# A change to a kernel

A Trainium2 kernel in raw Bass for eight cores. Each change is traced through the code before it is run; then its result is given, and at the end why.

## The inputs

From the reference program:

~~~python
D_MODEL = 1024
BATCH = 1
SEQ = 1024
DEPTH = 2
DEC_BATCH = 8
DEC_SEQ = 4
PAST_LEN = 2048
PAGE_SIZE = 128
D_MIX = D_MODEL
D_A = D_MIX // 2
HEAD_A = 64
N_HEADS_A = D_A // HEAD_A
LORA_W = 64
LORA_A = 64
LORA_G = 128
D_A_PROJ = 3 * D_A + LORA_W + LORA_A + LORA_G
SPLITS_A = (D_A, 2 * D_A, 3 * D_A, 3 * D_A + LORA_W, 3 * D_A + LORA_W + LORA_A)
D_B = D_MIX - D_A
S5_GROUP = 16
N_GROUPS_B = D_B // S5_GROUP
S5_STATE = 64
D_IN_AB = D_A_PROJ + D_B
HEAD_C = 128
HALF_C = HEAD_C // 2
N_HEADS_C = D_MIX // HEAD_C
SCALE_C = HALF_C ** -0.5
Q_BLOCK = 128
D_FF = 4 * D_MODEL
RMS_EPS = 1e-6
GN_EPS = 64e-5
DECAY_SCALE = math.exp(-0.5)
LAMBDA_INIT = 0.8 - 0.6 * math.exp(-0.3 * 1)
NEG_INF = -1e30
F32 = jnp.float32
kernel_name = 'hybrid_rwkv7_s5_diffattn_decoder_step'
~~~

The reference program's inputs, by name, type and shape, before any split over the cores:

~~~text
x_prompt: float32 [1, 1024, 1024]
x_sample: float32 [8, 4, 1024]
state_shift: float32 [8, 1792]
state_wkv: float32 [8, 8, 64, 64]
state_ssm_re: float32 [8, 32, 64]
state_ssm_im: float32 [8, 32, 64]
cache_k: float32 [160, 128, 8, 128]
cache_v: float32 [160, 128, 8, 128]
page_table: int32 [8, 16]
c_prompt: float32 [1, 1024]
c_sample: float32 [8, 1024]
norm_mix: float32 [2, 1024]
norm_mlp: float32 [2, 1024]
norm_f: float32 [1024]
w_ada: float32 [2, 1024, 6144]
b_ada: float32 [2, 6144]
w_out: float32 [2, 1024, 1024]
w_up: float32 [2, 1024, 4096]
w_down: float32 [2, 4096, 1024]
w_in_ab: float32 [1024, 2304]
rwkv_mu: float32 [1792]
rwkv_w0: float32 [512]
rwkv_w_up: float32 [64, 512]
rwkv_a0: float32 [512]
rwkv_a_up: float32 [64, 512]
rwkv_g_up: float32 [128, 512]
rwkv_k_k: float32 [512]
rwkv_k_a: float32 [512]
rwkv_r_k: float32 [8, 64]
rwkv_lnx_w: float32 [512]
rwkv_lnx_b: float32 [512]
s5_lam_re: float32 [32, 64]
s5_lam_im: float32 [32, 64]
s5_log_dt: float32 [32]
s5_b_re: float32 [32, 64, 16]
s5_b_im: float32 [32, 64, 16]
s5_c_re: float32 [32, 16, 64]
s5_c_im: float32 [32, 16, 64]
s5_d: float32 [32, 16]
s5_w_glu: float32 [512, 512]
s5_b_glu: float32 [512]
diff_w_qkv: float32 [1024, 3072]
diff_lq1: float32 [64]
diff_lk1: float32 [64]
diff_lq2: float32 [64]
diff_lk2: float32 [64]
diff_subln: float32 [128]
~~~

## The kernel

This version passes the check below. Parts that the changes do not touch are left out, as marked.

~~~python
import math
from contextlib import ExitStack
import numpy as np
import concourse.bass as bass
from concourse import mybir
F32 = mybir.dt.float32
I32 = mybir.dt.int32
F32R = mybir.dt.float32r
ALU = mybir.AluOpType
ACT = mybir.ActivationFunctionType
AX = mybir.AxisListType
P = 128
D = 1024
KT = D // P
CORES = 8
TP, NB, TS = 1024, 1, 4
NS = NB * TS
T = TP + NS
ND = NB + 1
# ... lines 20 to 29 left out
N_G, G_CH = 32, 16
# ... lines 31 to 34 left out
UW = P + 2 * NB
# ... lines 36 to 46 left out
for _name, _rows in (("norm_mix", 16), ("norm_mlp", 16), ("norm_f", 8), ("rwkv_mu", 14), ("rwkv_w0", 4),
                     ("rwkv_a0", 4), ("rwkv_k_k", 4), ("rwkv_k_a", 4), ("rwkv_r_k", 4), ("rwkv_lnx_w", 4),
                     ("rwkv_lnx_b", 4), ("s5_b_glu", 4), ("diff_subln", 1)):
    VEC[_name] = (sum(n for _, n in VEC.values()), _rows)
N_VEC = sum(n for _, n in VEC.values())
SH_M, SC_M, G_M, SH_F, SC_F, G_F = range(0, 48, 8)
N_ADA, ADA_FIRST = 48, 8
ADA_PAIR, ADA_S5_FIRST, ADA_S5_LAST = 6, 5, 3
ADA_S5 = range(N_ADA - ADA_S5_FIRST - ADA_S5_LAST, N_ADA)
AT_IN = ADA_FIRST
AT_U0 = AT_IN + 1 + 2 * N_PAIR + ADA_S5[0] - ADA_FIRST
AT_U = (AT_U0, AT_U0 + 3)
AT_ADA_S5 = [AT_U0 + 1, AT_U0 + 2] + [AT_U0 + 4 + i for i in range(len(ADA_S5) - 2)]
# ... lines 60 to 68 left out
def ada_batch(j):
    first = ADA_FIRST + j * ADA_PAIR
    return range(first, first + ADA_PAIR if j < N_PAIR - 1 else ADA_S5[0])
# ... lines 72 to 80 left out
def at_ada(n):
    if n in ADA_S5:
        return AT_ADA_S5[n - ADA_S5[0]]
    return n if n < ADA_FIRST else AT["ada", n]
# ... lines 85 to 95 left out
    before = [i for i in range(n) if slot_of(i) == slot_of(n)]
    last = before[-1] if before else None
    if n >= SPLIT_END and last < AT_OUT[0]:
        last = SPLIT_END - 1
    return last
def weight_stream(w):
# ... lines 102 to 118 left out
    u, late = dense(w_in, 0, 1792, 2), [ada[n] for n in ADA_S5]
# ... lines 120 to 125 left out
KIND = {step: kind for kind, steps in {
    "start": "step masks gain keep consts cond_sig silu vecs_turned cond_turned condT lam_dots lam_exps xin_turned xin_copied "
             "mod_sums mod_copied mod_turned mod_biased",
# ... lines 129 to 142 left out
    "s5": "scanned paired perm_made shift_turned shout_ready u_done u_copied s5_turned crow_turned crow_copied ut_turned ut_copied toeplitz by_used etx_turned rotated tm_made us_turned us_saved ut_zero "
          "etx_copied ety_turned ety_copied left h_states y_done gelu_done y_turned y_copied s5_states_turned "
          "sfin_rows d_rows dt_exp angles s5_funcs powers input_powers glu_sig glu_used",
# ... lines 146 to 151 left out
class Ledger:
# ... lines 153 to 159 left out
    def sig(self, engine, *steps, by=1):
        name = f"{engine}_{KIND.get(steps[0][0], steps[0][0])}"
# ... lines 162 to 165 left out
    def when(self, *step):
        if self.known is None:
            return self.sem("first_build"), 1
        name, value = self.known[step]
        return self.sem(name), value
    def own(self, engine, step):
        name = f"{engine}_{KIND.get(step[0], step[0])}"
# ... lines 173 to 191 left out
S5_ROWS = ("LOGDT", "LI", "DT", "AR", "AI", "MAG8", "FR", "FI", "C1", "S1", "A4R", "A4I", "P8C", "P8S", "LR", "DC",
           "TH", "W1", "W2", "W3", "W4")
U64, UI64, U16, NUI64, L16, L32, L64 = range(7)
U4, UI4, U4B, NUI4, L4 = range(5)
U_HALF = L8 + 1
U_UNITS = 2 * U_HALF
# ... lines 198 to 204 stand in the diff
N_HALF, HALF_SLOTS, PREP_LEAD, N_PREP = N_PAIR * TP // HW, 4 * TILE_LAG, 12, 10
POST = dict(zip((7, 8, 9, 10, 11, 19, 20, 21, 22, 23),
                ("mean", "center", "square", "var", "spread", "log", "exp", "norm", "gate", "out")))
POST_LAST = dict(enumerate(POST.values(), 7))
S_TM, S_D2, S_D4, S_D8, S_F, S_L1, S_L2, S_M1, S_M2, S_XY, S_ZQ, S_C0, S_C1 = range(N_STAGE)
N16 = N_PAIR * TS
# ... lines 211 to 230 left out
        first, last = (period * j if j else -PREP_LEAD), period * (j + 1) - 2 * ADA_PAIR - 1
# ... lines 232 to 246 left out
    bank, before, last, u = {}, {}, {6: None, 7: None}, 0
# ... lines 248 to 257 left out
def unit_free(unit):
    if unit is None:
        return ("mod_biased", ADA_FIRST - 1)
    return ("mod_biased", unit[1]) if unit[0] == "ada" else ("z_copied" if unit[0] == "z" else "lwa_made", unit[1], unit[2])
# ... lines 262 to 269 left out
class Memory:
    def __init__(self, nc, ctx):
# ... lines 272 to 292 left out
        self.ident, self.mean1, self.bd1 = (sb(n, [P, P]) for n in ("ident", "mean1", "bd1"))
# ... lines 294 to 302 left out
        self.shiftT = sb("shiftT", [P, ZT, NB])
# ... lines 304 to 308 left out
        self.core = sb("core_sb", [P, 1 + CORES])
# ... lines 310 to 314 left out
        self.banks = ctx.enter_context(nc.psum_tensor("banks", [P, 8, 512], F32))
# ... lines 316 to 319 left out
        self.srows = h[0:NB, 2048:2048 + ZT * P]
# ... lines 321 to 335 left out
        self.S, self.S1 = r.take(C64), r.take(C64)
# ... lines 337 to 344 left out
        self.Am, self.RN, self.SQo, self.RV = (r.take(HW) for _ in range(4))
# ... lines 346 to 355 left out
        self.few_lc, self.few_e2, self.few_sq, self.few_rk, self.few_rn, self.few_kn, self.few_bon, self.few_qo, self.few_rv = (
            r.take(N16) for _ in range(9))
# ... lines 358 to 363 left out
        self.few_kr, self.few_ka, self.few_kb = (r.take(2, N16) for _ in range(3))
# ... lines 365 to 376 left out
        self.few_s, self.few_s1, self.few_tt = (r.take(N_PAIR, C64) for _ in range(3))
# ... lines 378 to 380 left out
        self.U = r.take(N_G, L8, G_CH)
        r = Region(work, WORK)
        self.UsA = r.take(N_G, TS, G_CH, parts=NB)
        self.Us4 = r.take(N_G * G_CH, parts=NS)
        self.PWR, self.PWI = r.take(N_G, L8), r.take(N_G, L8)
        self.RPR, self.RPI = r.take(N_G, L8 - 1), r.take(N_G, L8 - 1)
        self.EC, self.ES = r.take(N_G, 17), r.take(N_G, 17)
        self.FC, self.FS = r.take(N_G, 8), r.take(N_G, 8)
# ... lines 389 to 391 left out
        self.BX, self.BY, self.CX, self.CY = (r.take(N_G, G_CH) for _ in range(4))
        r.at = BIG
        self.s5rows = r.take(3, P)
        self.c = {name: r.take(N_G) for name in S5_ROWS}
        assert lora_at <= BIG and BIG + 3 * P + N_G <= lora_at + T
        self.h0 = r.take(2, NB, N_G)
        self.h4, self.hfin = r.take(NB, N_G), r.take(N_G)
        self.rows2 = r.take(4, P)
        self.Hs = r.take(8, NC8 + 1)
        self.us = r.take(2, N_G)
# ... lines 402 to 413 left out
        self.UT = [r.take(8, UW), work[:, 8 * P:8 * P + 8 * UW].rearrange("p (g c) -> p g c", g=8)]
        self.q1, self.carry = r.take(8, G_CH), r.take(8, P)
        self.ETx, self.Tm = r.take(8, P), r.take(8, P)
        self.Yq = work[:, 0:8 * P].rearrange("p (j c) -> p j c", j=8)
        self.Yqs = r.take(4, P, parts=NB)
        r = Region(self.mbuf[:, 4 * T:8 * T], 4 * T)
        self.ETy, self.G1, self.q3 = (r.take(8, P) for _ in range(3))
# ... lines 421 to 452 left out
        self.g_m, self.g_f, self.gn, self.sf = (r.take(KT, TO) for _ in range(4))
# ... lines 454 to 483 left out
        led = Ledger(nc, ctx, known)
# ... lines 485 to 492 left out
def sync_program(nc, block, led, m, a, o):
    sig, when = led.sig, led.when
    @block.sync
    def _(sp):
        stream = weight_stream(a)
        def weights(first, last):
            for n in range(first, last):
# ... lines 500 to 505 left out
                for src, c0, cols in stream[n]:
                    kt = src.shape[0] // P
                    dst = m.slot(n)[:, at:at + kt * cols].rearrange("p (k c) -> p k c", k=kt)
                    sp.dma_start(dst, src[:, c0:c0 + cols].rearrange("(k p) c -> p k c", p=P)) \
                      .then_inc(*sig(f"slot{slot_of(n)}", ("weights_in", n), by=16))
# ... lines 511 to 525 left out
def gpsimd_program(nc, block, led, m, a, o):
    sig, when = led.sig, led.when
    @block.gpsimd
    def _(pool):
# ... lines 530 to 538 left out
        do(nc.gpsimd.memset(m.ident[:, :], 0.0))
        sel(m.ident[:, :], ALU.not_equal, 0, [[-1, P]], 1, fill=1.0)
# ... lines 541 to 574 left out
        dma(m.c["LOGDT"], a["s5_log_dt"].rearrange("(o g) -> o g", o=1).to_broadcast([P, N_G]), ("s5_rows_in",))
# ... lines 576 to 602 left out
        for v, (x, y) in enumerate((("re", "im"), ("im", "re"))):
            k = 8 + v
            pool.wait_ge(*when("crow_turned", k - 4))
            for h, src in enumerate((x, y)):
                pool.dma_start(m.rows2[0:N_G, k % 4, 64 * h:64 * h + 64], a[f"state_ssm_{src}"][0]) \
# ... lines 608 to 611 left out
        for i, who in enumerate(("s", "p")):
            pool.wait_ge(*when("sfin_rows", i))
            for h, n in enumerate(("re", "im")):
                dma(o[f"{who}_ssm_{n}"][0], m.s5rows[0:N_G, i, 64 * h:64 * h + 64], ("s5_out",))
# ... lines 616 to 655 left out
def tensor_program(nc, block, led, m):
    sig, when = led.sig, led.when
    banks = m.banks
    @block.tensor
    def _(pe):
        def mm(out, lhsT, rhs, start=True, stop=True):
            return nc.tensor.matmul(out, lhsT, rhs, start=start, stop=stop)
        def tr(out, in_):
            k = in_.shape[0]
            return nc.tensor.transpose(out, in_, m.ident[0:k, 0:k])
# ... lines 666 to 719 left out
        def dense_tiles(n0, items, src, ready=None):
            for n in range(n0, n0 + items):
                pe.wait_ge(*when("weights_in", n))
# ... lines 723 to 728 left out
        tr(banks[:, 0, 0:N_VEC], m.vrows[0:N_VEC, :])
        tr(banks[:, 0, 128:224], m.brows)
        for k in range(ZT):
            last = tr(banks[:, 2, k * NB:k * NB + NB], m.srows[:, k * P:k * P + P])
        last.then_inc(*sig("pe", ("vecs_turned",)))
        pe.wait_ge(*when("silu"))
        for k in range(KT):
            last = tr(banks[:, 1, k * ND:k * ND + ND], m.crows[:, k * P:k * P + P])
        last.then_inc(*sig("pe", ("cond_turned",)))
        for i, (t0, n) in enumerate(TILES):
            pe.wait_ge(*when("xin", i))
            for half in range(2):
                if i:
                    pe.wait_ge(*when("xin_copied", i - 1, half))
                for q in range(4):
                    k = half * 4 + q
                    last = tr(banks[:, 6 + half, q * P:q * P + n], m.yrow[0:n, i % 8, k * P:k * P + P])
                last.then_inc(*sig("pe", ("xin_turned", i, half)))
        def strip_sums(n, bank):
            for k in range(KT):
                s = slice(32 * (k % 4), 32 * (k % 4) + 32)
                ins = mm(banks[s, bank, 0:256], m.condT[:, k, :], m.wblock(at_ada(n))[:, k, :], k < 4, k >= 4)
            ins.then_inc(*sig("pe", ("mod_sums", n), ("weights_used", at_ada(n))))
        def strip_turn(n, bank):
            pe.wait_ge(*when("mod_copied", n))
            for h in range(2):
                last = mm(banks[:, bank, 256 + h * 16:256 + h * 16 + ND], m.modrow[:, h * P:h * P + P], m.pick[:, :])
            last.then_inc(*sig("pe", ("mod_turned", n)))
        def modulation(first, last):
            for n in range(first, last + 1):
                if n == first and n:
                    pe.wait_ge(*when("mod_biased", n - 1))
                elif n >= first + 2:
                    pe.wait_ge(*when("mod_biased" if n >= first + 3 else "mod_copied", n - 3 if n >= first + 3 else n - 2))
                if n < last:
                    pe.wait_ge(*when("weights_in", at_ada(n)))
                    strip_sums(n, 6 + n % 2)
                if n > first:
                    strip_turn(n - 1, 6 + n % 2)
# ... lines 768 to 781 left out
        def fill(steps):
            for kind, x, n, k in steps:
                unit = fill_unit(kind, x, n)
                bank = BANK[unit]
                if kind == "turn":
                    strip_turn(x, bank)
                elif kind == "ada":
                    pe.wait_ge(*when("weights_in", at_ada(x)))
                    pe.wait_ge(*when(*unit_free(BEFORE[unit])))
                    strip_sums(x, bank)
# ... lines 792 to 795 left out
                else:
                    zi, (t0, t1) = n // 3, CHUNKS[n % 3]
                    item = AT["v" if zi == 2 else "rk", x]
                    if k == 0:
                        pe.wait_ge(*when("weights_in", item))
# ... lines 801 to 805 left out
        def ada(batch):
            for n in batch:
                pe.wait_ge(*when("weights_in", at_ada(n)))
                pe.wait_ge(*when("mod_biased", n - 2 if n > batch[0] else n - 1))
                strip_sums(n, 6 + n % 2)
                if n > batch[0]:
                    strip_turn(n - 1, 6 + (n - 1) % 2)
            strip_turn(batch[-1], 6 + batch[-1] % 2)
# ... lines 814 to 818 left out
        def z_tile(n):
            item, at = ((AT_IN, n * P), (AT["rk", 0], (n - 2) * 1024), (AT["v", 0], 0))[(n >= 2) + (n == 4)]
            w = m.wblock(item)[:, :, at:at + P] if n < 2 else m.wblock(item, P, at)
            if n in (0, 2, 4):
                pe.wait_ge(*when("weights_in", item))
# ... lines 824 to 831 left out
        def u_unit(i):
            half, q = U_ORDER[i]
            n = AT_U[half]
            if i % U_HALF == 0:
                pe.wait_ge(*when("weights_in", n))
# ... lines 837 to 845 left out
        for s, old, new, prep, post, step in slots():
            for tile in (old, new):
                if tile:
                    tensor_rwkv_stage(pe, led, m, mm, tr, *tile)
            tensor_rwkv_around(pe, led, m, mm, prep, post)
            if step is not None:
                tensor_few(pe, led, m, mm, tr, step)
# ... lines 853 to 856 left out
        pe.wait_ge(*when("mod_biased", ada_batch(N_PAIR - 1)[-1]))
        for r in range(3):
            last = tr(banks[:, 6, r * 32:r * 32 + 32], m.s5rows[0:32, r, :])
        last.then_inc(*sig("pe", ("s5_turned",)))
        pe.wait_ge(*when("few_out_copied"))
        for j in range(N_PAIR):
            last = tr(banks[0:C64, 7, j * P:j * P + P], m.SF[:, j, :])
        last.then_inc(*sig("pe", ("states_turned",)))
        for i in range(len(U_IN_POST), U_UNITS):
            u_unit(i)
            if i == U_SHIFT:
# ... lines 868 to 870 left out
                for k in range(ZT):
                    last = tr(banks[0:ND, 4 + k // 4, (k % 4) * P:(k % 4) * P + P], m.lastz[:, k, :])
                last.then_inc(*sig("pe", ("shift_turned",)))
            if U_CROW <= i < U_CROW + 10:
                k = i - U_CROW
                pe.wait_ge(*when("crow_in", k))
                pe.wait_ge(*(when("crow_copied", k - 2) if k >= 2 else when("shout_ready")))
                n_rows = P if k < 8 else N_G
                tr(banks[:, 4 + k % 2, 0:n_rows], m.rows2[0:n_rows, k % 4, :]).then_inc(*sig("pe", ("crow_turned", k)))
            if i - 1 in U_ADA:
                n = ADA_S5[U_ADA.index(i - 1)]
                strip_turn(n, 6 + n % 2)
            if i in U_ADA:
                n = ADA_S5[U_ADA.index(i)]
                pe.wait_ge(*when("weights_in", at_ada(n)))
                pe.wait_ge(*(when("mod_biased", n - 2) if n - 2 in ADA_S5 else when("shout_ready")))
# ... lines 887 to 899 stand in the diff
        for part in range(3):
            pe.wait_ge(*when("y_copied", 3, part))
        pe.wait_ge(*when("weights_in", AT_GLU))
        for ft in range(4):
# ... lines 904 to 915 stand in the diff
        def up(g):
            hid = [x[:, 2 * (g % 2):2 * (g % 2) + 2, :] for x in (m.mhi, m.mlo)]
            split_item(up_item(g), 2, KT, m.hhi, m.hlo, norm_steps(0, 1) if g == 0 else None)
            return hid
        def down(g):
            i = 2 * (g % 2)
# ... lines 922 to 951 left out
        def own_items(n0, items, src, ready):
            for n in range(n0, n0 + items):
                i = n_own[0]
                n_own[0] += 1
                pe.wait_ge(*when("weights_in", n))
# ... lines 957 to 974 left out
        for h in range(KT):
            tr(banks[:, 4 + h // 4, (h % 4) * P:(h % 4) * P + P], m.kown[:, h, 0:OWN])
        for h in range(KT):
            last = tr(banks[0:NS, 6 + h // 4, (h % 4) * P:(h % 4) * P + P], m.kown[:, h, OWN:TO])
# ... lines 979 to 981 left out
        for s in range(H_C + 2):
# ... lines 983 to 991 left out
            for c in range(2):
# ... lines 993 to 995 left out
                if c == 0:
# ... lines 997 to 999 left out
                    for kb in range(8):
                        last = tr(banks[:, 4 + kb // 4, (kb % 4) * P:(kb % 4) * P + P],
# ... lines 1002 to 1010 left out
        tensor_sample_attention(pe, led, m, mm, tr)
# ... lines 1012 to 1023 left out
        for h in range(KT):
            tr(banks[:, h // 4, (h % 4) * P:(h % 4) * P + P], m.ho[:, h, 0:OWN])
        for h in range(KT):
            last = tr(banks[0:NS, 2 + h // 4, (h % 4) * P:(h % 4) * P + P], m.ho[:, h, OWN:TO])
        last.then_inc(*sig("pe", ("y_turned_rows",)))
def tensor_rwkv_stage(pe, led, m, mm, tr, g, stage):
    sig, when = led.sig, led.when
    j, _, cols = place(g)
    banks, p = m.banks, g % 2
# ... lines 1033 to 1036 left out
    us = (2 * p, 2 * p + 1)
    HALF = (slice(0, C64), slice(C64, P))
    units = [(h, ch) for h in range(2) for ch in range(2)]
    def cell(bank, ch, i, n=1):
# ... lines 1041 to 1053 left out
    elif stage == S_D2:
# ... lines 1055 to 1061 left out
        for i, src in enumerate((KA[:, 0, own], KA[:, 1, own], m.Z[:, j % 2, 2, cols], KR0[:, own])):
            last = tr(banks[:, a, i * P:i * P + P], src)
        last.then_inc(*sig("pe", ("tm_turned", g)))
    elif stage == S_D4:
# ... lines 1066 to 1068 left out
        for h, u in enumerate(us):
# ... lines 1070 to 1076 left out
    elif stage == S_D8:
        pe.wait_ge(*when("d4_copied", g))
        pe.wait_ge(*when("d4_copied_t", g))
        for h, u in enumerate(us):
# ... lines 1081 to 1085 left out
    elif stage == S_F:
# ... lines 1087 to 1089 left out
        for h, u in enumerate(us):
# ... lines 1091 to 1095 left out
    elif stage in (S_L1, S_M1):
# ... lines 1097 to 1100 left out
        for h, u in enumerate(us):
# ... lines 1102 to 1106 left out
    elif stage in (S_L2, S_M2):
# ... lines 1108 to 1110 left out
        for h, u in enumerate(us):
# ... lines 1112 to 1114 left out
    elif stage == S_XY:
        pe.wait_ge(*when("f_level", g, 2))
        pe.wait_ge(*when("rhs_ready", g))
        for h, u in enumerate(us):
# ... lines 1119 to 1141 left out
        bank, k = (a, b)[ch], g % N_TILE
# ... lines 1143 to 1153 left out
def tensor_rwkv_around(pe, led, m, mm, prep, post):
    sig, when = led.sig, led.when
# ... lines 1156 to 1158 left out
    if post:
        h, name = post
        j, _, cols = half_place(h)
# ... lines 1162 to 1182 left out
def tensor_few(pe, led, m, mm, tr, step):
    sig, when = led.sig, led.when
    bank = m.banks[:, 7, :]
# ... lines 1186 to 1189 left out
    if step == 1:
# ... lines 1191 to 1195 left out
        for j in range(N_PAIR):
            last = tr(bank[:, 64 + j * C64:64 + j * C64 + C64], m.SOUT[:, 1, j * P:j * P + P])
        last.then_inc(*sig("pe", ("few_sums",)))
    elif step == 5:
        pe.wait_ge(*when("few_ready"))
        for i, src in enumerate((m.few_kb[:, 0, :], m.few_kb[:, 1, :], None, m.few_kr[:, 0, :])):
            last = tr(rows[:, i * P:i * P + P], m.few_v if src is None else src)
# ... lines 1203 to 1251 left out
        mm(bank[:, 0:N16], m.bd1[:, :], m.few_sq)
        for j in range(N_PAIR):
            last = mm(bank[:, N16 + j * TS:N16 + j * TS + TS], m.lorw[:, 1, j * P:j * P + P], m.sgd[:, TP:T])
        last.then_inc(*sig("pe", ("few_var",)))
    elif step == 24:
        pe.wait_ge(*when("few_mixed"))
# ... lines 1258 to 1264 stand in the diff
        return [(gg, 8 * q + gg, (gg % 2) * 256) for gg in range(8)]
    def turn_inputs(q):
        pe.wait_ge(*(when("rotated", q - 1) if q else when("u_copied", U_UNITS - 1)))
        for gg, g, c0 in groups(q):
# ... lines 1269 to 1275 stand in the diff
                turn_inputs(q)
            for odd in range(2):
                for pair in range(4):
                    j, rows = 2 * pair + odd, slice(32 * pair, 32 * pair + 32)
                    last = mm(banks[rows, 4 + gg // 4, (gg % 4) * P:(gg % 4) * P + P],
                              m.BBp[:, gg, 1 - odd:3 - odd, :].rearrange("p j n -> p (j n)"),
                              m.CAp[:, gg, 7 - j:15 - j, :].rearrange("p j n -> p (j n)"), not odd, bool(odd))
        last.then_inc(*sig("pe", ("toeplitz", q)))
    def turn_x(q):
        pe.wait_ge(*when("input_powers", q))
        pe.wait_ge(*(when("h_states", q - 1) if q else when("mod_biased", ADA_S5[ADA_S5_FIRST - 1])))
        for gg in range(8):
            last = tr(banks[:, 6 + gg // 4, (gg % 4) * P:(gg % 4) * P + P], m.ABx[:, gg, :, :].rearrange("p j n -> p (j n)"))
        last.then_inc(*sig("pe", ("etx_turned", q)))
    def turn_y(q):
        pe.wait_ge(*when("etx_copied", q))
        if q == 0:
            pe.wait_ge(*when("perm_made"))
        for gg in range(8):
            last = mm(banks[:, 6 + gg // 4, (gg % 4) * P:(gg % 4) * P + P],
# ... lines 1296 to 1301 stand in the diff
                last = mm(banks[:, 6 + half, (gg % 4) * P:(gg % 4) * P + P], m.perm, m.G1[:, gg, :])
            last.then_inc(*sig("pe", ("paired", q, half)))
    def left(q):
        pe.wait_ge(*when("ety_copied", q))
        pe.wait_ge(*when("ut_copied", q))
        pe.wait_ge(*when("tm_made", q))
        if q:
            pe.wait_ge(*when("y_copied", q - 1, 2))
        for gg, g, c0 in groups(q):
# ... lines 1311 to 1328 stand in the diff
        for part in range(3):
            for jj in range(4):
                c0 = jj * P
                if part < 2:
                    last = tr(banks[:, part, c0:c0 + P], m.Yq[:, 4 * part + jj, :])
                else:
# ... lines 1335 to 1351 stand in the diff
        if q < 3:
            turn_y(q + 1)
def tensor_sample_attention(pe, led, m, mm, tr):
    sig, when = led.sig, led.when
    banks = m.banks
    pe.wait_ge(*when("o_copied", H_C - 1))
    pe.wait_ge(*when("o_copied", H_C - 2))
    def turn_page(b, p):
# ... lines 1360 to 1362 left out
        for half in range(2):
            if e:
                pe.wait_ge(*when("page_copied", e - 1, half))
            for q in range(4):
                h = half * 4 + q
                last = tr(banks[:, 4 + half, q * P:q * P + P], m.page(n)[:, h * P:h * P + P])
            last.then_inc(*sig("pe", ("page_turned", e, half), *([("page_used", n)] if half else [])))
    def turn_outputs(b):
        pe.wait_ge(*when("os_copied", b))
        for i in range(2):
            last = tr(banks[:, 7, i * P:i * P + P], m.Os[:, i, :])
# ... lines 1374 to 1376 left out
    for b in range(NB):
# ... lines 1378 to 1422 left out
    turn_outputs(NB - 1)
def vector_program(nc, block, led, m):
    sig, when = led.sig, led.when
    banks, v = m.banks, nc.vector
    vec = m.vec
    @block.vector
    def _(ve):
# ... lines 1430 to 1439 left out
        def cp(out, x, *steps):
            do(v.tensor_copy(out, x), *steps)
# ... lines 1442 to 1449 left out
        ident = m.ident
# ... lines 1451 to 1455 left out
        cp(m.eye[0:C64, :], m.ident[0:C64, 0:C64])
        cp(m.eye[C64:P, :], m.ident[C64:P, C64:P])
# ... lines 1458 to 1463 left out
        cp(m.shiftT[:, :, :], banks[:, 2, 0:ZT * NB].rearrange("p (k b) -> p k b", b=NB))
        ve.wait_ge(*when("cond_turned"))
        do(v.memset(m.condT[:, :, :], 0.0))
        do(v.tensor_reduce(m.pick[:, :], ident[:, :].rearrange("p (s b) -> p b s", s=4)[:, 0:ND, :], AX.X, ALU.add))
# ... lines 1468 to 1491 left out
        ve.wait_ge(*when("mod_biased", ADA_FIRST - 1))
# ... lines 1493 to 1577 left out
        ve.wait_ge(*when("mod_biased", ADA_S5[ADA_S5_FIRST - 1]))
# ... lines 1579 to 1584 left out
        for ft in range(4):
            n, s = next_set()
            ve.wait_ge(*when("glu_sig", ft))
            tt(m.mT[:, 4 + ft, :], m.yT[:, ft, :], m.sT, ALU.mult, ("glu_used", ft), *([("mixed", 0)] if ft == 3 else []))
            split_y(4 + ft)
# ... lines 1590 to 1611 left out
        def hidden_square(g, t):
            n, _ = next_set()
# ... lines 1614 to 1645 left out
        for _ in range(8):
# ... lines 1647 to 1689 left out
        ve.wait_ge(*when("mod_biased", N_ADA - 1))
# ... lines 1691 to 1734 left out
def vector_rwkv_stage(led, m, V_, g, stage):
    ve, do, tt, ts, stt, cp = (V_[x] for x in ("ve", "do", "tt", "ts", "stt", "cp"))
    when, banks, p = led.when, m.banks, g % 2
    j, k, _ = place(g)
    a, b, c = 4, 2 * p, 2 * p + 1
    KR1, QO, h = m.Z[:, j % 2, 0, place(g)[2]], m.mT[:, j, place(g)[2]], g // 4
    us = slice(2 * p, 2 * p + 2)
    F, PW = m.FF[:, us, :], m.PW
    def cells(bank, first=0):
# ... lines 1744 to 1748 left out
    elif stage == S_D2:
        ve.wait_ge(*when("d2", g))
        cp(PW[:, 0, us, :], cells(b), ("d2_copied", g))
    elif stage == S_D4:
        ve.wait_ge(*when("d4", g))
        tt(F, F, cells(b, 2), ALU.add)
        cp(PW[:, 0, us, :], cells(b), ("d4_copied", g))
# ... lines 1756 to 1761 left out
    elif stage in (S_L1, S_M1):
        lv = int(stage == S_M1)
        ve.wait_ge(*when("level_p1", g, lv))
        cp(PW[:, 0, us, :], cells(b), ("level_copied", g, lv))
# ... lines 1766 to 1774 left out
    elif stage in (S_C0, S_C1):
        ch = stage - S_C0
        q, bank = 2 * k + ch, (a, b)[ch]
        Q, _, D = (m.QTD[:, 2 * p + ch, i, :] for i in range(3))
# ... lines 1779 to 1791 left out
    ve, do, tt, ts, stt, cp = (V_[x] for x in ("ve", "do", "tt", "ts", "stt", "cp"))
    when, around, M = led.when, m.banks[:, 5, :], ALU.mult
# ... lines 1794 to 1826 left out
def vector_rwkv_post(led, m, V_, h, name):
    ve, tt, ts, stt = (V_[x] for x in ("ve", "tt", "ts", "stt"))
    when, around = led.when, m.banks[:, 5, :]
    j, _, cols = half_place(h)
# ... lines 1831 to 1844 left out
def vector_few(led, m, V_, step):
    ve, do, tt, ts, stt, cp = (V_[x] for x in ("ve", "do", "tt", "ts", "stt", "cp"))
    when, M, A = led.when, ALU.mult, ALU.add
    bank, rows = m.banks[:, 7, :], m.banks[0:N16, 7, :]
# ... lines 1849 to 1892 left out
    elif step == 8:
# ... lines 1894 to 1898 left out
        stt(m.few_ff, m.fewG[:, :, 2, :], -1.0, mid(m.ident[0:N16, 0:N16], 2), M, A, ("few_masked",))
# ... lines 1900 to 1935 left out
def vector_s5(nc, led, m, V_):
    when = led.when
    ve, do, tt, ts, stt, cp = (V_[x] for x in ("ve", "do", "tt", "ts", "stt", "cp"))
    banks, v = m.banks, nc.vector
    A, S, M = ALU.add, ALU.subtract, ALU.mult
# ... lines 1941 to 1986 left out
    tmp8 = m.q3.rearrange("p g c -> p (g c)")[:, 0:N_G * 8].rearrange("p (g i) -> p g i", g=N_G)
# ... lines 1988 to 2006 left out
    for _ in range(3):
# ... lines 2008 to 2013 left out
    for R, I in ((m.EC, m.ES), (m.FC, m.FS)):
# ... lines 2015 to 2026 left out
    do(v.memset(m.Hs[:, :, 0:1], 0.0))
# ... lines 2028 to 2031 left out
    def input_powers(q):
        gs = slice(8 * q, 8 * q + 8)
        bx, by = over(m.BX[:, gs, :], L8 - 1), over(m.BY[:, gs, :], L8 - 1)
        pr, pi = rep(m.RPR[:, gs, :], G_CH), rep(m.RPI[:, gs, :], G_CH)
        t, lo = wide(m.q3)[:, :, 0:L8 - 1, :], slice(0, L8 - 1)
        tt(m.ABx[:, :, lo, :], bx, pr, M)
        tt(t, by, pi, M)
        tt(m.ABx[:, :, lo, :], m.ABx[:, :, lo, :], t, S)
        cp(m.ABx[:, :, 7, :], m.BX[:, gs, :], ("input_powers", q))
# ... lines 2041 to 2060 left out
    ve.wait_ge(*when("crow_copied", 1))
    output_powers(0)
    input_powers(0)
# ... lines 2064 to 2066 left out
    ve.wait_ge(*when("us_saved"))
    for UT in m.UT:
        do(v.memset(UT[64:128, :, P:P + NB], 0.0))
        do(v.memset(UT[0:64, :, P + NB:UW], 0.0), *([("ut_zero",)] if UT is m.UT[1] else []))
    for q in range(4):
        gs = slice(8 * q, 8 * q + 8)
        COS, SIN = m.turns[q]
        ve.wait_ge(*when("toeplitz", q))
        if q:
            ve.wait_ge(*when("y_done", q - 1))
        for gg in range(8):
            g = 8 * q + gg
            stt(m.Tm[:, gg, :], m.ident[:, :], DC[:, g:g + 1], banks[:, 4 + gg // 4, (gg % 4) * P:(gg % 4) * P + P], M, A,
                *([("tm_made", q)] if gg == 7 else []))
# ... lines 2081 to 2086 stand in the diff
        tt(m.G1, bx[:, :, 0:P], COS, M)
        tt(m.G1, m.G1, m.q3, A)
        t, u = m.q1[:, :, 0:NB], m.q1[:, :, NB:2 * NB]
        tt(t, m.h0[:, 0, :, gs].rearrange("p b g -> p g b"), rep(A4R[:, gs], NB), M)
        tt(t, t, bx[:, :, P + NB:UW], A, ("rotated", q))
        tt(u, m.h0[:, 1, :, gs].rearrange("p b g -> p g b"), rep(A4I[:, gs], NB), M)
        tt(m.h4[:, :, gs].rearrange("p b g -> p g b"), t, u, S)
        for gg in range(8):
            g = 8 * q + gg
            mag = MAG8[:, g:g + 1].to_broadcast([P, NC8])
            do(v.tensor_tensor_scan(m.G1[:, gg, :], mag, m.G1[:, gg, :], 0.0, M, A), *([("scanned", q, gg // 4)] if gg % 4 == 3 else []))
        tt(m.Hs[:, :, 1:129], m.G1, COS, M)
        for half in range(2):
            ve.wait_ge(*when("paired", q, half))
        partner = banks[:, 6:8, :].rearrange("p b (g c) -> p (b g) c", g=4)
# ... lines 2102 to 2111 stand in the diff
    ve, do, tt, ts, stt, cp, red = (V_[x] for x in ("ve", "do", "tt", "ts", "stt", "cp", "red"))
    banks, v, ident = m.banks, nc.vector, m.ident
    ve.wait_ge(*when("o_done", H_C - 1))
    ve.wait_ge(*when("qs_saved"))
    by_row = ident[:, :].rearrange("p (g u c q) -> p u g q c", u=4, c=2, q=4)
    for half in range(2):
        red(m.csel[:, 16 * half:16 * half + 16].rearrange("p (g q) -> p g q", q=4), by_row[:, half, :, :, :], ALU.add)
    c1 = ident[:, :].rearrange("p (a c q) -> p a c q", c=2, q=4)[:, :, 1, :]
# ... lines 2120 to 2124 left out
    red(m.sel4, ident[:, :].rearrange("p (a q) -> p q a", q=4), ALU.add)
# ... lines 2126 to 2139 left out
    def outputs(b):
        ve.wait_ge(*when("os_turned", b))
        src = banks[:, 7, 0:256].rearrange("p (h s) -> p h s", s=32)
        cp(m.oo[:, :, OWN:TO], src[:, :, 0:4], ("os_done", b), *([("oT_done",)] if b == NB - 1 else []))
    qpad(0)
    for b in range(NB):
# ... lines 2146 to 2151 left out
        for p in range(N_PAGES):
# ... lines 2153 to 2159 left out
            if b and p == 2:
                outputs(b - 1)
# ... lines 2162 to 2173 left out
        if b + 2 < NB:
# ... lines 2175 to 2177 left out
    outputs(NB - 1)
def scalar_program(nc, block, led, m, a):
    sig, when = led.sig, led.when
    banks, vec = m.banks, m.vec
    @block.scalar
    def _(ac):
# ... lines 2184 to 2190 left out
        def cp(out, x, *steps):
            do(nc.scalar.copy(out, x), *steps)
# ... lines 2193 to 2222 left out
        def bias_rows(n, bank):
            layer, s = n // 24, (n % 24) * 2
            for h in range(2):
                act(m.modT[:, layer, s + h, :], banks[:, bank, 256 + h * 16:256 + h * 16 + ND], ACT.Identity,
                    *([("mod_biased", n)] if h else []), bias=m.bT[:, layer * 48 + s + h:layer * 48 + s + h + 1])
# ... lines 2228 to 2281 left out
        def fill(steps):
            for kind, x, n, k in steps:
# ... lines 2284 to 2293 left out
                elif kind == "ada":
                    mod_row(x, x == ADA_FIRST, BANK["ada", x])
                elif kind == "turn":
                    mod_bias(x, BANK["ada", x])
        def mod_row(n, first, bank):
            ac.wait_ge(*when("mod_sums", n))
            if not first:
                ac.wait_ge(*when("mod_turned", n - 1))
            cp(m.modrow, banks[:, bank, 0:256], ("mod_copied", n))
        def mod_bias(n, bank):
            ac.wait_ge(*when("mod_turned", n))
            bias_rows(n, bank)
        def ada(batch):
            for n in list(batch) + [batch[-1] + 1]:
                if n in batch:
                    mod_row(n, n == batch[0], 6 + n % 2)
                if n > batch[0]:
                    mod_bias(n - 1, 6 + (n - 1) % 2)
# ... lines 2312 to 2369 left out
        def crow(k):
# ... lines 2371 to 2375 left out
            else:
                dst, sign = m.h0[:, k % 2, 0, :], (1.0, -1.0)[k % 2]
                src = src[:, 0:N_G]
            cp(dst[0:64], src[0:64])
            act(dst[64:128], src[64:128], ACT.Copy, ("crow_copied", k), scale=sign)
        for i in range(len(U_COPY_IN_POST), U_UNITS):
# ... lines 2382 to 2388 left out
            if i == U_SHIFT:
                shift_rows()
            if U_CROW <= i < U_CROW + 10:
                crow(i - U_CROW)
            if i - 1 in U_ADA:
                n = ADA_S5[U_ADA.index(i - 1)]
                mod_bias(n, 6 + n % 2)
            if i in U_ADA:
                n = ADA_S5[U_ADA.index(i)]
# ... lines 2398 to 2405 stand in the diff
                ac.wait_ge(*when("y_done", q - 2))
            UT, gs = m.UT[q % 2], slice(8 * q, 8 * q + 8)
            for i in range(4):
                cp(UT[:, 2 * i:2 * i + 2, 0:P], banks[:, i, :].rearrange("p (g c) -> p g c", g=2)[:, :, 0:P])
            if q == 0:
                ac.wait_ge(*when("ut_zero"))
            cp(UT[0:64, :, P], m.us[0:64, 0, gs])
            cp(UT[64:128, :, P + NB], m.us[64:128, 1, gs], ("ut_copied", q))
        def turned_matrix(q, step, dst, copied):
            ac.wait_ge(*when(step, q))
            for half in range(2):
# ... lines 2417 to 2427 stand in the diff
                g0 = 64 * i
                src = banks[:, i, :].rearrange("p (g j n) -> p g j n", g=4, n=G_CH)
                dst = m.Yq[:, :, g0:g0 + 64].rearrange("p j (g n) -> p g j n", n=G_CH)
                act(dst, src, ACT.Gelu_apprx_tanh)
                src = banks[0:NB, 2 + i, :].rearrange("p (g j n) -> p g j n", g=4, n=G_CH)[:, :, 0:4, :]
                dst = m.Yqs[:, :, g0:g0 + 64].rearrange("p j (g n) -> p g j n", n=G_CH)
                act(dst, src, ACT.Gelu_apprx_tanh, *([("gelu_done", q)] if i else []))
            if q < 3:
                turned_matrix(q + 1, *matrix_x)
            ac.wait_ge(*when("y_turned", q))
            for part in range(3):
# ... lines 2439 to 2441 left out
                else:
                    dst, src = smp(m.yT[:, q, :]).rearrange("p b j -> p j b"), src[:, :, 0:NB]
                cp(dst, src, ("y_copied", q, part))
            if q < 3:
                turned_matrix(q + 1, *matrix_y)
        ac.wait_ge(*when("s5_states_turned"))
        cp(m.s5rows[0:N_G, 0, :], banks[0:N_G, 6, 0:P], ("sfin_rows", 0))
        cp(m.s5rows[0:N_G, 1, :], banks[0:N_G, 6, P:2 * P], ("sfin_rows", 1))
        def split_y(k):
            cp(m.hhi[:, k, :], m.mT[:, k, :], ("y_hi", k))
        def split_weights(n):
            if n >= SPLIT_END:
                return
            ac.wait_ge(*when("weights_in", n))
# ... lines 2456 to 2464 left out
        split_weights(AT_OUT[0])
        for ft in range(4):
            n, s = next_set()
            ac.wait_ge(*when("set_done", n))
            if ft:
                ac.wait_ge(*when("glu_used", ft - 1))
# ... lines 2471 to 2480 stand in the diff
        def split_norm(layer, w):
            for k in range(KT):
                ac.wait_ge(*when("h_scaled", layer, w, k))
                u, G, sh = m.sq[:, k % 2, :], m.gain[:, layer, w, k, :], m.modT[:, layer, (SH_M, SH_F)[w] + k, :]
                for i, cols in enumerate((slice(0, TP), slice(TP, T))):
                    act(u[:, cols], u[:, cols], ACT.Identity, bias=sh[:, i:i + 1], scale=G[:, i:i + 1])
                cp(m.hhi[:, k, :], u, ("h_hi", layer, w, k))
        ac.wait_ge(*when("s5_out"))
        for _ in range(8):
# ... lines 2490 to 2504 left out
        def down(g):
            for _ in range(KT):
# ... lines 2507 to 2586 left out
def scalar_rwkv_stage(ac, led, m, act, cp, g, stage):
    when, banks, p = led.when, m.banks, g % 2
    a, b, c = 4, 2 * p, 2 * p + 1
    us = slice(2 * p, 2 * p + 2)
    def cells(bank):
        return banks[:, bank, 0:P].rearrange("p (u t) -> p u t", t=C64)
    if stage == S_D2:
        ac.wait_ge(*when("d2", g))
        cp(m.PW[:, 1, us, :], cells(c), ("d2_copied_t", g))
        ac.wait_ge(*when("tm_turned", g))
        cp(m.TM[:, p, :, :], banks[:, a, :].rearrange("p (i f) -> p i f", i=4), ("tm_ready", g))
    elif stage == S_D4:
        ac.wait_ge(*when("d4", g))
        cp(m.PW[:, 1, us, :], cells(c), ("d4_copied_t", g))
    elif stage == S_D8:
        ac.wait_ge(*when("d8", g))
        cp(m.PW[:, 0, us, :], cells(c), ("d8_copied", g))
# ... lines 2604 to 2607 left out
    elif stage in (S_L1, S_M1):
        lv = int(stage == S_M1)
        ac.wait_ge(*when("level_p1", g, lv))
        cp(m.FT[:, us, :], cells(a), ("level_copied_t", g, lv))
# ... lines 2612 to 2620 left out
    when = led.when
# ... lines 2622 to 2637 left out
def scalar_rwkv_post(ac, led, m, act, h, name):
    when = led.when
    j, _, cols = half_place(h)
# ... lines 2641 to 2649 left out
    when, bank = led.when, m.banks[:, 7, :]
# ... lines 2651 to 2663 left out
def scalar_sample_attention(nc, ac, led, m, act, cp):
    when = led.when
    banks = m.banks
    for b in range(NB):
# ... lines 2668 to 2680 left out
_OUTS = [("y_prompt", (1, OWN, D)), ("y_sample", (NB, TS, D)), ("p_shift", (1, 1792)), ("p_wkv", (1, 8, 64, 64)),
         ("p_ssm_re", (1, 32, 64)), ("p_ssm_im", (1, 32, 64)), ("p_k", (1, OWN, H_C, P)), ("p_v", (1, OWN, H_C, P)),
         ("s_shift", (NB, 1792)), ("s_wkv", (NB, 8, 64, 64)), ("s_ssm_re", (NB, 32, 64)), ("s_ssm_im", (NB, 32, 64)),
         ("s_k", (NB, TS, H_C, P)), ("s_v", (NB, TS, H_C, P))]
_BY_ROWS = ("y_prompt", "p_k", "p_v")
_BY_SAMPLE = ("x_sample", "state_shift", "state_wkv", "state_ssm_re", "state_ssm_im", "page_table", "c_sample")
def kernel(**inputs):
# ... lines 2688 to 2700 left out
    _, known = build(None)
    nc, _ = build(known)
# ... lines 2703 to 2709 left out
    return tuple(joined(n) for n, _ in _OUTS)
~~~

## The check

Each version is built for the chip and then run in the instruction-level simulator with its race detector on. The run must end, and the outputs must be finite and agree with the reference within bounds. A version can fail by a data race, a semaphore race, a deadlock, NaN or inf, wrong values, a read of memory that it has not written, or a refusal by the build. The simulator fills memory that was never written with NaN and refuses most reads of bytes that still belong to an earlier tile.

## Change 1, to the kernel above

~~~diff
--- before.py
+++ after.py
@@ -198,7 +198,7 @@
 U_ORDER = [(half, q) for half in range(2) for q in (L8, *range(L8))]
 U_IN_POST = {"mean": 0, "var": 1, "gate": 2}
 U_COPY_IN_POST = {"var": 0, "exp": 1}
-U_SHIFT, U_CROW, U_ADA, U_US = 4, 6, (5, 7, 12, 14, 16), 15
+U_SHIFT, U_CROW, U_ADA, U_US = 4, 6, (5, 7, 11, 13, 15), 16
 N_TILE, N_STAGE, TILE_LAG = TP // P, 13, 7
 N_ALL = N_PAIR * N_TILE
 HW = 4 * P
@@ -887,13 +887,13 @@
                 strip_sums(n, 6 + n % 2)
             if i == U_US:
                 pe.wait_ge(*when("us_in"))
-                pe.wait_ge(*when("crow_copied", 9))
+                pe.wait_ge(*when("mod_biased", ADA_S5[ADA_S5_FIRST - 2]))
                 for g in range(N_G):
                     us = m.UsA[:, g, :, :].rearrange("p j n -> p (j n)")
-                    mm(banks[0:64, 4, g:g + 1], us, m.ident[0:NB, 0:NB])
-                    last = mm(banks[64:128, 4, N_G + g:N_G + g + 1], us, m.ident[0:NB, 0:NB])
+                    mm(banks[0:64, 7, g:g + 1], us, m.ident[0:NB, 0:NB])
+                    last = mm(banks[64:128, 7, N_G + g:N_G + g + 1], us, m.ident[0:NB, 0:NB])
                 last.then_inc(*sig("pe", ("us_turned",)))
-        tensor_s5(pe, led, m, mm, tr)
+        tensor_s5(pe, led, m, mm, tr, strip_sums, strip_turn)
         pe.wait_ge(*when("s5_states"))
         tr(banks[0:N_G, 6, 0:P], m.h4[:, 0, :])
         tr(banks[0:N_G, 6, P:2 * P], m.hfin).then_inc(*sig("pe", ("s5_states_turned",)))
@@ -904,12 +904,6 @@
             w = m.slot(AT_GLU).rearrange("p (k c) -> p k c", k=4)
             ptile(lambda k: w[:, k, ft * P:ft * P + P], lambda k: m.yT[:, k, :], kts=4,
                   used=AT_GLU if ft == 3 else None)
-            if ft:
-                n = ADA_S5[ADA_S5_FIRST + ft - 1]
-                pe.wait_ge(*when("weights_in", at_ada(n)))
-                pe.wait_ge(*(when("mod_biased", n - 1) if ft > 1 else when("sfin_rows", 1)))
-                strip_sums(n, 7)
-                strip_turn(n, 7)
         for n in range(4):
             split_item(AT_OUT[0] + n, 2, KT, m.hhi, m.hlo, [("y_split", k) for k in range(KT)] if n == 0 else None)
         norm_sums((0, 1))
@@ -1258,7 +1252,7 @@
         for j in range(N_PAIR):
             last = tr(bank[0:C64, j * P:j * P + P], m.few_s1[:, j, :])
         last.then_inc(*sig("pe", ("few_out",)))
-def tensor_s5(pe, led, m, mm, tr):
+def tensor_s5(pe, led, m, mm, tr, strip_sums, strip_turn):
     sig, when = led.sig, led.when
     banks = m.banks
     def groups(q):
@@ -1269,7 +1263,7 @@
             last = tr(banks[:, gg // 2, c0:c0 + P], m.U[:, g, :, :].rearrange("p j n -> p (j n)"))
         last.then_inc(*sig("pe", ("ut_turned", q)))
     def toeplitz(q):
-        pe.wait_ge(*(when("by_used", q - 1) if q else when("us_saved")))
+        pe.wait_ge(*(when("by_used", q - 1) if q else when("crow_copied", 9)))
         pe.wait_ge(*when("powers", q))
         for gg, g, _ in groups(q):
             if q and gg == 4:
@@ -1296,6 +1290,8 @@
                       m.ABx[:, gg, :, :].rearrange("p j n -> p (j n)"), m.perm)
         last.then_inc(*sig("pe", ("ety_turned", q)))
     def pair_up(q):
+        if q < 3:
+            pe.wait_ge(*when("mod_biased", ADA_S5[ADA_S5_FIRST + q]))
         for half in range(2):
             pe.wait_ge(*when("scanned", q, half))
             for gg in range(4 * half, 4 * half + 4):
@@ -1311,18 +1307,21 @@
             mm(banks[:, gg // 2, c0:c0 + UW], m.ETx[:, gg, :], m.UT[q % 2][:, gg, :])
             last = mm(banks[:, 4 + gg // 2, c0:c0 + UW], m.ETy[:, gg, :], m.UT[q % 2][:, gg, :])
         last.then_inc(*sig("pe", ("left", q)))
-    def outputs(q):
-        pe.wait_ge(*when("h_states", q))
+    def out_at(gg):
+        return banks[:, gg // 4, (gg % 4) * P:(gg % 4) * P + P]
+    def outputs_of_inputs(q):
         if q < 3:
             pe.wait_ge(*when("ut_copied", q + 1))
         for gg, g, _ in groups(q):
-            UT = m.UT[q % 2][:, gg, :]
-            out = banks[:, gg // 4, (gg % 4) * P:(gg % 4) * P + P]
-            outs = banks[0:NB, 2 + gg // 4, (gg % 4) * P:(gg % 4) * P + P]
-            mm(out, UT[:, 0:P], m.Tm[:, gg, :], True, False)
-            mm(out, m.Hs[:, gg, 0:P], m.carry[:, gg, :], False, True)
-            mm(outs, UT[:, P:P + NB], m.Tm[:, gg, :], True, False)
-            last = mm(outs, m.h0[:, 0, :, g], m.carry[:, gg, :], False, True)
+            mm(out_at(gg), m.UT[q % 2][:, gg, 0:P], m.Tm[:, gg, :], gg % 4 == 0, False)
+        for gg, g, _ in groups(q):
+            outs = banks[0:NB, 2 + gg // 4, (gg % 4) * P:(gg % 4) * P + 64]
+            mm(outs, m.UT[q % 2][:, gg, P:P + NB], m.Tm[:, gg, 0:64], True, False)
+            mm(outs, m.h0[:, 0, :, g], m.carry[:, gg, 0:64], False, True)
+    def outputs_of_states(q):
+        pe.wait_ge(*when("h_states", q))
+        for gg, g, _ in groups(q):
+            last = mm(out_at(gg), m.Hs[:, gg, 0:P], m.carry[:, gg, :], False, gg % 4 == 3)
         last.then_inc(*sig("pe", ("y_done", q)))
     def turn_outputs(q):
         pe.wait_ge(*when("gelu_done", q))
@@ -1335,17 +1334,22 @@
                     last = tr(banks[:, 2, c0:c0 + NB], m.Yqs[:, jj, :])
         last.then_inc(*sig("pe", ("y_turned", q)))
     toeplitz(0)
+    turn_x(0)
     turn_inputs(0)
-    turn_x(0)
     turn_y(0)
     for q in range(4):
         left(q)
         if q < 3:
+            n = ADA_S5[ADA_S5_FIRST + q]
+            pe.wait_ge(*when("weights_in", at_ada(n)))
+            strip_sums(n, 7)
+            strip_turn(n, 7)
             toeplitz(q + 1)
         else:
-            pe.wait_ge(*when("by_used", q))
+            pe.wait_ge(*when("rotated", q))
         pair_up(q)
-        outputs(q)
+        outputs_of_inputs(q)
+        outputs_of_states(q)
         if q < 3:
             turn_x(q + 1)
         turn_outputs(q)
@@ -2081,6 +2085,8 @@
         cp(m.carry, m.CAp[:, :, 8:16, :].rearrange("p g j n -> p g (j n)"))
         if q < 3:
             output_powers(q + 1)
+            ve.wait_ge(*when("ety_turned", q))
+            input_powers(q + 1)
         ve.wait_ge(*when("left", q))
         bx, by = (banks[:, b:b + 4, :].rearrange("p b (g c) -> p (b g) c", g=2) for b in (0, 4))
         tt(m.q3, by[:, :, 0:P], SIN, M, ("by_used", q))
@@ -2102,10 +2108,7 @@
         tt(m.q3, partner, SIN, M)
         tt(m.Hs[:, :, 1:129], m.Hs[:, :, 1:129], m.q3, S)
         cp(m.hfin[:, gs], m.Hs[:, :, 128], ("h_states", q), *([("s5_states",)] if q == 3 else []))
-        if q < 3:
-            ve.wait_ge(*when("ety_turned", q))
-            input_powers(q + 1)
-        if q == 0:
+        if q == 1:
             rotations(3)
 def vector_sample_attention(nc, led, m, V_):
     when = led.when
@@ -2398,8 +2401,8 @@
                 mod_row(n, False, 6 + n % 2)
             if i == U_US:
                 ac.wait_ge(*when("us_turned"))
-                cp(m.us[0:64, 0, :], banks[0:64, 4, 0:N_G])
-                cp(m.us[64:128, 1, :], banks[64:128, 4, N_G:2 * N_G], ("us_saved",))
+                cp(m.us[0:64, 0, :], banks[0:64, 7, 0:N_G])
+                cp(m.us[64:128, 1, :], banks[64:128, 7, N_G:2 * N_G], ("us_saved",))
         def turned_inputs(q):
             ac.wait_ge(*when("ut_turned", q))
             if q >= 2:
@@ -2417,11 +2420,14 @@
                 cp(dst[:, 4 * half:4 * half + 4, :], banks[:, 6 + half, :].rearrange("p (g c) -> p g c", g=4),
                    *([(copied, q)] if half else []))
         matrix_x, matrix_y = ("etx_turned", m.ETx, "etx_copied"), ("ety_turned", m.ETy, "ety_copied")
+        turned_matrix(0, *matrix_x)
         turned_inputs(0)
-        turned_matrix(0, *matrix_x)
         turned_matrix(0, *matrix_y)
         for q in range(4):
             if q < 3:
+                n = ADA_S5[ADA_S5_FIRST + q]
+                mod_row(n, False, 7)
+                mod_bias(n, 7)
                 turned_inputs(q + 1)
             ac.wait_ge(*when("y_done", q))
             for i in range(2):
@@ -2471,10 +2477,6 @@
             for c, (t0, t1) in enumerate(CHUNKS):
                 act(m.sT[:, t0:t1], banks[:, s + c, 0:t1 - t0], ACT.Sigmoid, *([("glu_sig", ft), ("set_free", n)] if c == 2 else []),
                     bias=vec("s5_b_glu", ft))
-            if ft:
-                n = ADA_S5[ADA_S5_FIRST + ft - 1]
-                mod_row(n, False, 7)
-                mod_bias(n, 7)
             ac.wait_ge(*when("glu_used", ft))
             split_y(4 + ft)
         split_weights(AT_OUT[0] + 1)
~~~

### Trace

1. The diff, in order.
- Constants: `U_ADA` becomes (5, 7, 11, 13, 15) and `U_US` 16.
- PE at `U_US`: the 64 us matmuls move from bank 4 to bank 7. Their wait changes from `crow_copied` 9 to `mod_biased` of `ADA_S5[3]`.
- The GLU loops of PE and ACT lose the last three ada strips (bank 7).
- `toeplitz(0)` waits on `crow_copied` 9 instead of `us_saved`.
- `pair_up(q)` gains a wait on `mod_biased` for q<3.
- `outputs` splits into `outputs_of_inputs` and `outputs_of_states` (banks 0-3), with new start flags. The sample part narrows to 64 columns.
- PE prologue: `turn_x(0)` moves ahead of `turn_inputs(0)`. In the q loop a strip on bank 7 is inserted between `left(q)` and `toeplitz(q+1)`. For q=3 the wait becomes `rotated`.
- DVE: `input_powers(q+1)` moves up before the `left` wait, and `rotations(3)` moves to q==1.
- ACT: the us copies read bank 7, `turned_matrix(0, x)` comes first, and `mod_row`/`mod_bias` enter the q loop.

2. The ada schedule. `N_ADA`=48 with 5+3 gives `ADA_S5` = 40..47. Units i = 5, 7, 11, 13, 15 carry n = 40..44, in banks 6, 7, 6, 7, 6. At i=16 PE first runs `strip_turn(44, 6)` and then the us block. Does bank 7 still hold a strip at that point? Its last strip is n=43, turned at i=14, and the new wait is `mod_biased` 43 (`ADA_S5[5-2]` = `ADA_S5[3]`). That closes the entry to bank 7.

3. The exit from bank 7 after the us block. ACT at i=16 runs `mod_bias(44, ...)` under `if i - 1 in U_ADA`. Only afterwards does it wait for `us_turned` and copy `banks[0:64, 7, 0:N_G]` and `banks[64:128, 7, N_G:2 * N_G]`, signalling `us_saved`. What does PE next write in bank 7? `turn_x(0)` writes banks 6 + gg//4, that is 6 and 7. It waits on `input_powers` 0 and `mod_biased` of `ADA_S5[4]`=44. The second of these fires on ACT before the us copies.

4. Do other waits ahead of `turn_x(0)` cover those copies? `toeplitz(0)` waits on `crow_copied` 9 (i=15 on ACT, earlier than the copies) and `powers` 0. On DVE `output_powers(0)` and `input_powers(0)` both precede `ve.wait_ge(*when("us_saved"))`, so neither carries it. `turn_inputs(0)` does wait on `u_copied` 17, a later ACT step, but the diff moves it after `turn_x(0)`. Unit 17's own waits are left out, so this stays a strong suspicion. Columns 0:64 of bank 7 would be overwritten, or the bank shared by PE and ACT at once.

5. `left(q)` and the inserted strip. `left` writes `banks[:, gg // 2, ...]` and `banks[:, 4 + gg // 2, c0:c0 + UW]`. For gg=6 and 7 the second target is bank 7, columns 0:130 and 256:386 (`UW` = 128+2). DVE waits on `left` q and reads `by` = `banks[:, 4:8, :]` viewed with g=2, columns 0:P: bank 7 columns 0:128 and 256:384. It signals `by_used` q on `tt(m.q3, by[:, :, 0:P], SIN, M, ("by_used", q))`.

6. Does PE wait for `by_used` before touching bank 7 again? After `left(0)` the new lines are `pe.wait_ge(*when("weights_in", at_ada(n)))`, `strip_sums(n, 7)`, `strip_turn(n, 7)`. The printed `strip_sums` has no wait. Its first four matmuls write `banks[s, 7, 0:256]` over all four 32-partition strips with start set. The `by_used` wait stands in `toeplitz(q + 1)`, one call later. `weights_in` reports a DMA into a weight slot; its printed trigger is that load and says nothing of DVE's read for this q.

7. Could order come indirectly? `strip_turn` waits on `mod_copied`, from ACT's `mod_row`, which waits on `mod_sums` and `mod_turned` n-1. None involves DVE, and all follow the first overwrite. On DVE the delay has grown: `input_powers(1)` now comes before the `left` wait, after `output_powers(1)`, so DVE tends to read late. For q=0, n=45, gg=6's 128 columns are overwritten by strip sums. `strip_turn` then writes 256:258 and 272:274, inside gg=7's columns. q=1 (n=46) and q=2 (n=47) repeat this; q=3 has no strip.

8. What the chip says about it: the Trainium skill's PSUM page states that a TensorE write and a VectorE access to one bank and quadrant at once raise a collision, and that the engines need a semaphore between them. Here the very bytes overlap as well. ACT's `mod_row` copy from bank 7 is likewise unordered with DVE's `by` read, although both are reads.

9. Accumulation in the split outputs. In bank 0, gg=0 starts and clears the bank's bits; gg=1..3 use start False on clear columns and overwrite. `outputs_of_states` then adds on set bits. Banks 2 and 3 complete each sample pair before the next start. The consumer reads `[:, :, 0:4, :]`, 4·16=64 columns, so the narrowing fits. This part holds.

10. Cycle check. ACT in loop q does `mod_row`, `mod_bias`, `turned_inputs(q+1)`, then `y_done`. PE does `left`, strip, `toeplitz` with `turn_inputs`, `pair_up`, outputs. The orders match, and `mod_turned` 44 was issued at i=16. DVE's earlier `ety_turned` q comes from `turn_y(q)`, issued before `left(q)`. No cycle appears in the printed lines.

11. Weighing. The strip on bank 7 between `left(q)` and `by_used` q lacks any ordering with DVE's read, on every schedule. The us copy against `turn_x(0)` is a second race of the same kind, possibly met earlier. Wrong values could also result, but the race detector should report the unordered PSUM access first. The forecast is a data race.

Verdict before the run: it fails with a data race (chance of passing: 4 in 100).

### Result

The version failed with a data race.

~~~text
PsumBankConflict: PSUM bank conflict (core 0): PE WRITE(banks) and the earlier Activation READ(banks) both use PSUM bank 7, partitions 0-31, and nothing orders them: the earlier instruction is Activation instruction #790 and engine PE is only synchronized with Activation instructions through #789.
Prior Instruction I-23494 : ACT TensorCopy wait:S[pe_s5]>=30 out=[dt.float32@work_set+10952:[[16432, 64], [1, 32]]] in=[dt.float32@banks_set+3584:[[4096, 64], [1, 32]]]  update:S[scalar_start]++1
Current Instruction I-6795 :  PE Matmult out=[dt.float32@banks_set+3584:[[4096, 128], [1, 128]]] in=[dt.float32@ident_set:[[128, 128], [1, 128]], dt.float32@mix_buffer_set+7696:[[8224, 128], [1, 128]]] start_tensor_calc=True stop_tensor_calc=True is_transpose=True tile_size=(128, 128) tile_position=(0, 0) 
~~~

## Trying a fix

Steps 3 and 4 found it: Activation instruction #790 is the first us copy, offset 3584 = 7·512 is bank 7, and the PE transpose is `turn_x(0)`. PE must wait for `us_saved` there. Step 7's slip needs `by_used` q before `strip_sums(n, 7)`.

~~~diff
--- before.py
+++ after.py
@@ -1279,4 +1279,6 @@
         pe.wait_ge(*when("input_powers", q))
         pe.wait_ge(*(when("h_states", q - 1) if q else when("mod_biased", ADA_S5[ADA_S5_FIRST - 1])))
+        if q == 0:
+            pe.wait_ge(*when("us_saved"))
         for gg in range(8):
             last = tr(banks[:, 6 + gg // 4, (gg % 4) * P:(gg % 4) * P + P], m.ABx[:, gg, :, :].rearrange("p j n -> p (j n)"))
@@ -1343,4 +1345,5 @@
             n = ADA_S5[ADA_S5_FIRST + q]
             pe.wait_ge(*when("weights_in", at_ada(n)))
+            pe.wait_ge(*when("by_used", q))
             strip_sums(n, 7)
             strip_turn(n, 7)
~~~

The two us copies precede `turn_x(0)`, and DVE's read of `by` precedes each strip in bank 7. No cycle is added: `us_saved` needs only the already issued `us_turned`, and `by_used` q needs only `left` q and earlier work. The remaining risk is a fault hidden so far in left-out lines, such as the buffers behind `modrow` or the moved `rotations(3)`. Passing is likelier than not. Chance of passing: 77 in 100.

The patched version passed the check.

The pass confirms that both waits together leave no reported fault and no deadlock; it was not run on a chip. Each wait adds a missing order, so this is a cure, and the change keeps its moved blocks. The `by_used` hunk was not tested alone, and no message named that race. `strip_sums(n, 7)` now waits for DVE's read of `by`. The wait on `by_used` q-1 inside `toeplitz` stays, now redundant for q of 1 to 3.

## Why change 1 failed

The rule comes from the Trainium skill's PSUM page: a TensorE write and a ScalarE or VectorE access to one bank and quadrant need a semaphore between them.

Before the change, `toeplitz(0)` waited on `us_saved`, the us block lay in bank 4, and `turn_x(0)` stood behind `turn_inputs(0)`.

By that page a chip would be exposed too, wherever the two overlap: error 1004 and wrong read data. A transpose landing before the copy would also destroy the us columns.

The trace in hindsight. Steps 3 and 4 decided it. Step 4 left unit 17's waits open; "only synchronized with Activation instructions through #789" settles that they do not help. Step 11 put the strip against `by_used` first and called the us copy "possibly met earlier"; `turn_x(0)` does precede `left(0)` in PE's order. The strip race of steps 6 and 7 follows from the printed lines, but no message reports it; the patched version waits on `by_used` q before `strip_sums`.

To carry over. When a scratch result moves to another PSUM bank and the PE blocks after it are reordered, check that the first new writer of that bank is ordered after the last read, by a wait on that read's own step, on a later compute step of the reading engine, or on something that has itself waited for one of these. A wait on an earlier step of the reading engine does not give that order.
